# A change to a kernel

A Trainium2 kernel in raw Bass. Each change is traced through the code before it is run; then its result is given, and at the end why.

## The inputs

From the reference program:

~~~python
D_MODEL = 1024
BATCH = 1
SEQ = 256
DEPTH = 2
N_A = DEPTH // 2
N_B = DEPTH - N_A
CONV_W = 3
HEAD_DIM = 64
N_HEADS = D_MODEL // HEAD_DIM
N_KV_HEADS = 4
GROUP = N_HEADS // N_KV_HEADS
WINDOW = 128
BLOCK = 128
ROT_DIM = HEAD_DIM // 4
ROPE_THETA = 500000.0
D_FF = ((8 * D_MODEL // 3 + 255) // 256) * 256
EPS = 1e-6
NEG = -1e30
DEPTH_2 = 1
MLA_HEADS = 8
Q_LORA_RANK = 256
KV_LORA_RANK = 128
QK_NOPE_DIM = 64
QK_ROPE_DIM = 32
V_HEAD_DIM = 64
MLA_SCALE = (QK_NOPE_DIM + QK_ROPE_DIM) ** -0.5
Q_BLOCK = 128
RET_HEADS = 8
RET_HEAD_DIM = 64
RET_CHUNK = 128
D_MIX = MLA_HEADS * V_HEAD_DIM + RET_HEADS * RET_HEAD_DIM
D_FF_2 = 2816
ROPE_THETA_2 = 10000.0
IN_SIZES = (Q_LORA_RANK, KV_LORA_RANK, QK_ROPE_DIM,
            RET_HEADS * RET_HEAD_DIM, RET_HEADS * RET_HEAD_DIM,
            RET_HEADS * RET_HEAD_DIM, RET_HEADS * RET_HEAD_DIM)
D_IN = sum(IN_SIZES)
SPLIT_POINTS = tuple(int(s) for s in np.cumsum(IN_SIZES)[:-1])
_drawn_inputs = setup_inputs
def setup_inputs(seed=0):
    out = dict(first_inputs(seed))
    for name, value in second_inputs(seed + 1).items():
        if name != "x":
            out[name + "_2"] = value
    return out
def setup_inputs(seed=0):
    import zlib
    import numpy as np
    out = dict(_drawn_inputs(seed))
    spreads = {}
    factors = {'b_sinks': 4.022,
     'ffn1_norm_2': 8.0,
     'mix_norm_2': 7.213,
     'q_norm_2': 8.0,
     'kv_norm_2': 8.0,
     'ffn2_norm_2': 23.341}
    for name, (base, spread) in spreads.items():
        noise = np.random.default_rng([zlib.crc32(name.encode()), seed]).standard_normal(out[name].shape)
        drawn = base * np.exp(spread * noise) if base else spread * noise
        out[name] = __import__('jax').numpy.asarray(drawn.astype(out[name].dtype))
    for name, factor in factors.items():
        out[name] = (out[name] * factor).astype(out[name].dtype)
    return out
~~~

## The kernel

This version passes the check below. Parts that the changes do not touch are left out, as marked.

~~~python
import math
from contextlib import ExitStack
import numpy as np
import concourse.bass as bass
from concourse import mybir
F32 = mybir.dt.float32
F32R = mybir.dt.float32r
BF16 = mybir.dt.bfloat16
I32 = mybir.dt.int32
ALU = mybir.AluOpType
ACT = mybir.ActivationFunctionType
AX = mybir.AxisListType
P = 128
D = 1024
KT = D // P
SEQ = 256
EPS = 1e-6
NEG = -1e30
HEADS, KV_HEADS, HD = 16, 4, 64
PAIRS = HEADS // 2
ROT_HALF = 8
MLA_HEADS, NOPE, PE_DIM, QK = 8, 64, 32, 96
Q_RANK, KV_RANK = 256, 128
LATENT = Q_RANK + KV_RANK + PE_DIM
RET_HEADS, RHALF = 8, 32
# ... lines 26 to 28 left out
RAW = 4
EARLY = 4
# ... lines 31 to 58 left out
CONV = 67
FEATS = CONV + 24
C_ID, C_FEATS = 0, 128
C_ROPE = C_FEATS + FEATS
# ... lines 63 to 69 stand in the diff
FILL = {("D", 1): 6, ("T", 1): 7, ("Y10", 2): 8, ("T", 2): 9}
FIRST_BEFORE_TURN = 5
# ... lines 72 to 79 left out
def columns(n, p):
    t, a, first, count, _ = heads_of(n)
# ... lines 82 to 85 left out
def refill(step, freed, n=None):
    for _ in range(len(freed) if n is None else min(n, len(freed))):
        step("R", freed.pop(0), 1, 0)
def walk_block_step(ph, s, shift, step, freed, open_end=None):
    def fill(name):
        if ph.mixer and (name, s) in FILL:
# ... lines 92 to 138 left out
    g, first, last = ph.g_chunk(b), b == 0, b == ph.nb - 1
# ... lines 140 to 176 left out
def walk_phase(eng, ph, step, trips, freed, open_end=None):
# ... lines 178 to 199 left out
    def project(j, t, c):
        step("proj", j, t, c)
        if t == 1:
            freed.append(B_FIRST + 4 * j + c)
# ... lines 204 to 206 left out
    def output(t, kt):
        step("O", t, kt)
        if t == 1:
            freed.append(B_WO + kt)
# ... lines 211 to 280 left out
    for kt in range(3, 6):
# ... lines 282 to 289 left out
    for kt in range(6, 8):
# ... lines 291 to 306 left out
    for kt in range(5, 7):
        output(1, kt)
    refill(step, freed, 4)
def walk_latent(step, freed, open_end):
    def project(i, t, c):
        step("X", i, t, c)
        if t == 1:
            freed.append(C_X[i] + c)
# ... lines 315 to 319 left out
    def output(t, kt):
        step("Oc", t, kt)
        if t == 1:
            freed.append(C_WO + kt)
# ... lines 324 to 326 left out
    refill(step, freed, 1)
    projects(0, 0, range(1, 4))
    walk_prep(step, 1, C_INDEX)
# ... lines 330 to 414 stand in the diff
    step("join", 0, C_INDEX)
    for kt in range(4, 6):
        output(1, kt)
    refill(step, freed, 1)
    walk_prep(step, 0, C_INDEX + 1)
    for kt in range(6, 8):
# ... lines 421 to 425 left out
    freed = []
# ... lines 427 to 455 left out
    parts, rest = [], 2 * math.pi
    for _ in range(5):
# ... lines 458 to 461 left out
def build(nc, x_in, stream, consts_in, table_in, pos_in, posts_in, out):
    with ExitStack() as ctx:
        def sem(name):
            return ctx.enter_context(nc.semaphore(name))
        def rows2(name):
            return [sem(f"{name}{t}") for t in range(2)]
        at = [(nc.sbuf_base + 63) // 64 * 64]
        def place(name, shape, dt, offset=None):
            size = int(np.prod(shape[1:])) * (2 if dt == BF16 else 4)
            if offset is None:
                offset = at[0]
                at[0] += (size + 63) // 64 * 64
            assert offset + size <= nc.sbuf_usable_end, (name, offset + size)
            return nc.alloc_sbuf_tensor_at(name, shape, dt, offset=offset)
# ... lines 476 to 479 left out
        xTh = [place(f"xTh{t}", [P, KT, P], F32R) for t in range(2)]
        xTl = [place(f"xTl{t}", [P, KT, P], F32R) for t in range(2)]
        h = [place(f"h{t}", [P, D], F32) for t in range(2)]
        post = place("post", [P, D], F32)
        junk = [place(f"junk{t}", [P, D], BF16) for t in range(2)]
        consts = place("consts", [P, CONSTS], F32)
# ... lines 486 to 492 left out
        lsum = [place(f"lsum{t}", [P, 16], F32) for t in range(2)]
        lrec = [place(f"lrec{t}", [P, 16], F32) for t in range(2)]
        gn = [place(f"gn{i}", [P, 4, 8], F32) for i in range(2)]
# ... lines 496 to 500 left out
        latTh = place("latTh", [P, 3, P], F32R, actT_at)
        latTl = place("latTl", [P, 3, P], F32R, actT_at + 3 * P * 4)
        union = at[0]
        hg = [place(f"hg{t}", [P, D], F32) for t in range(2)]
        gate = [place(f"gate{t}", [P, 256], F32) for t in range(2)]
# ... lines 506 to 511 left out
        at[0] = union
# ... lines 513 to 521 left out
        at[0] = union
        mqT = place("mqT", [QK, MLA_HEADS, SEQ], F32)
        rqT = place("rqT", [P, 4, SEQ], F32, union)
        rkT = place("rkT", [P, 4, SEQ], F32, union + 4 * SEQ * 4)
        mkT_at = at[0]
# ... lines 527 to 548 stand in the diff
        feats = consts[:, C_FEATS:C_ROPE]
# ... lines 550 to 556 stand in the diff
        pss = [stat[:, 54 + 2 * t:56 + 2 * t] for t in range(2)]
        ss_end = stat[:, 58:59]
        pms = [stat[:, 8 + t:9 + t] for t in range(2)]
        prr = [stat[:, 10 + t:11 + t] for t in range(2)]
        lss = [stat[:, 12 + 2 * t:14 + 2 * t] for t in range(2)]
        lms = [stat[:, 16 + 2 * t:18 + 2 * t] for t in range(2)]
        lrr = [stat[:, 20 + 2 * t:22 + 2 * t] for t in range(2)]
        half_neg = stat[:, 24:32]
# ... lines 565 to 570 left out
        pD = [ctx.enter_context(nc.psum_tensor(f"pD{t}", [P, D], F32)) for t in range(2)]
        pG = [ctx.enter_context(nc.psum_tensor(f"pG{t}", [P, 512], F32)) for t in range(2)]
        pT = [ctx.enter_context(nc.psum_tensor(f"pT{t}", [P, 512], F32)) for t in range(2)]
# ... lines 574 to 592 left out
        halo_zero = sem("halo_zero")
        q_done0 = sem("q_done0")
        qkv_ready, rope_done, qkT_psum = rows2("qkv_ready"), sem("rope_done"), rows2("qkT_psum")
        kqT_act, kqT_dve = rows2("kqT_act"), rows2("kqT_dve")
        s_done, sm_ready, p_ready, pn_ready = sem("s_done"), sem("sm_ready"), sem("p_ready"), sem("pn_ready")
        sink_set = sem("sink_set")
# ... lines 599 to 617 stand in the diff
        ax_ready, e_ready, lg_ready = sem("ax_ready"), sem("e_ready"), sem("lg_ready")
# ... lines 619 to 651 left out
        def x_product(eng, i, t):
            if t == 0:
                eng.wait_ge(x_done0, i + 1)
            else:
                eng.wait_ge(w_freed, C_X[i] + 4)
# ... lines 657 to 688 left out
        def _(pool):
            links = [0]
            def link(ins):
                links[0] += 1
                ins.then_inc(pool_chain, 1)
                pool.wait_ge(pool_chain, links[0])
# ... lines 695 to 758 left out
            def rope(t, part, ph):
# ... lines 760 to 773 left out
                pool.tensor_tensor(b, tmp[2], tmp[3], ALU.add).then_inc(rope_done, 1)
            def S(n, ph):
                for p in range(2):
# ... lines 777 to 780 left out
                    _, _, _, count, keys = heads_of(n)
# ... lines 782 to 795 stand in the diff
                co, si = (x[:, t, :].unsqueeze(1).broadcast_to([P, 8, RHALF]) for x in (cos2, sin2))
                x1, x2 = z[:, :, 0:RHALF], z[:, :, RHALF:HD]
                if t or part:
                    pool.wait_ge(rrope_done[t if part else 0], 1 if part else 2)
                pool.tensor_tensor(ttmp[0][:], x1, co, ALU.mult).then_inc(rot_part, 1)
                pool.tensor_tensor(ttmp[1][:], x2, si, ALU.mult).then_inc(rot_part, 1)
                pool.tensor_tensor(ttmp[2][:], x1, si, ALU.mult).then_inc(rot_part, 1)
                pool.tensor_tensor(ttmp[3][:], x2, co, ALU.mult).then_inc(rot_part, 1)
                pool.wait_ge(rot_part, 4 * (2 * t + part + 1))
                pool.tensor_tensor(x1, ttmp[0][:], ttmp[1][:], ALU.subtract)
                pool.tensor_tensor(x2, ttmp[2][:], ttmp[3][:], ALU.add).then_inc(rrope_done[t], 1)
            def decay(hd, ph):
                pool.wait_ge(dm_exp, 3 * (hd + 1))
                pool.tensor_tensor(dm[hd][:, P:2 * P], dm[hd][:, P:2 * P], dtmp[hd % 2][:], ALU.mult).then_inc(dm_ready, 1)
# ... lines 810 to 816 stand in the diff
                pool.tensor_tensor(rr[0], ms[0], half_neg[:, 0:1], ALU.pow).then_inc(end_r, 1)
                pool.wait_ge(end_r, 1)
# ... lines 819 to 825 stand in the diff
                    steps[name](*args, ph)
            walk(NoLoop(), lambda name, *a, ph=None: None if name in in_loop else step(name, *a, ph=ph))
        @block.scalar
        def _(sc):
# ... lines 830 to 838 left out
            def refill(first, n, shift, ph):
                for c in range(first + RING, first + RING + n):
                    if c < N_CHUNKS:
                        split_high(c + shift * RING, c, shift)
# ... lines 843 to 960 left out
            def PT(n, p, ph):
# ... lines 962 to 965 left out
            def AT(t, a, ph):
                sc.wait_ge(pv_done, 3 * a + (3 if t else 1))
                sc.activation(xTh[t][:, 4 * a:4 * a + 4, :].rearrange("p k r -> p (k r)"),
                              pv_bank(t, a), ACT.Copy).then_inc(aoh_ready[t], 1)
            def X(i, t, c, ph):
                if c == 3 and i < 4:
# ... lines 972 to 974 left out
                    dst = [lat[t][:], rqk[t][:, 0:512], rqk[t][:, 512:1024], rv[t][:]][i]
# ... lines 976 to 995 stand in the diff
                sc.activation(mk[:, :, 0:NOPE], pG[1][:].rearrange("p (a f) -> p a f", a=8), ACT.Copy,
# ... lines 997 to 1008 stand in the diff
                for x in range(2):
# ... lines 1010 to 1027 stand in the diff
                sc.activation(dtmp[hd % 2][:], rel[:, 2 * P:3 * P], ACT.Exp, scale=b).then_inc(dm_exp, 1)
# ... lines 1029 to 1048 stand in the diff
            links = [0]
            def chain(ins):
                links[0] += 1
                return ins.then_inc(ve_chain, 1)
            def joined():
                ve.wait_ge(ve_chain, links[0])
# ... lines 1055 to 1058 left out
            def refill(first, n, shift, ph):
                for c in range(first + RING, first + RING + n):
                    if c < N_CHUNKS:
                        split_low(c + shift * RING, c)
# ... lines 1063 to 1206 left out
            def N(n, ph):
                t, _, _, count, keys = heads_of(n)
                for p in range(2):
# ... lines 1210 to 1213 left out
                    ve.tensor_tensor(unit(pr, n, p, 0), unit(pr, n, p, 0),
                                     lrec[t][:, cols].unsqueeze(2).broadcast_to([P, count, P * keys]), ALU.mult).then_inc(pn_ready, 1)
            def AT(t, a, ph):
                ve.wait_ge(aoh_ready[t], a + 1)
                ve.tensor_tensor(xTl[t][:, 4 * a:4 * a + 4, :].rearrange("p k r -> p (k r)"), pv_bank(t, a),
# ... lines 1219 to 1229 stand in the diff
                chain(ve.tensor_tensor(tmp[2], x1, si, ALU.mult))
                chain(ve.tensor_tensor(tmp[3], x2, co, ALU.mult))
                joined()
                chain(ve.tensor_tensor(x1, tmp[0], tmp[1], ALU.subtract))
                return ve.tensor_tensor(x2, tmp[2], tmp[3], ALU.add)
            def U(t, ph):
                if t == 0:
                    ve.wait_ge(sincos_ready, 2)
                half = PE_DIM // 2
                co, si = (x[:, t, 0:32:2] for x in (cos2, sin2))
                kp = lat[t][:, Q_RANK + KV_RANK:LATENT]
                tmp = [mpT[0][:, i * 128:i * 128 + 128].rearrange("p (a f) -> p a f", a=8) for i in range(4)]
                chain(rotate(kp[:, 0:half], kp[:, half:PE_DIM], co, si, [x[:, 0, :] for x in tmp]))
                joined()
                ve.wait_ge(u_out[t], 4)
                ve.tensor_copy(mk[:, :, NOPE:QK], kp.unsqueeze(1).broadcast_to([P, MLA_HEADS, PE_DIM])).then_inc(mqk_ready[t], 1)
# ... lines 1246 to 1252 stand in the diff
            def MS(v, ph):
                t, j = v // 4, v % 4
                ve.wait_ge(ms_psum, v + 1)
                chain(ve.tensor_reduce(mx[t][:, 2 * j:2 * j + 2], pG[v % 2][:].rearrange("p (x k) -> p x k", x=2), AX.X, ALU.max,
# ... lines 1257 to 1329 stand in the diff
            def three_passes(dst, ah, al, where, n, start, stop):
                hi, lo = w_high[:, where:where + n], w_low[:, where:where + n]
                pe.matmul(dst, ah, hi, start=start, stop=False)
                pe.matmul(dst, ah, lo, start=False, stop=False)
                return pe.matmul(dst, al, hi, start=False, stop=stop)
            def turned(dst, src):
                return pe.transpose(dst, src, ident)
# ... lines 1337 to 1341 left out
            def first(t, kt0, kt1, ph):
# ... lines 1343 to 1515 left out
                    mm.then_inc(x_done0, 1)
            def LAT_(t, ph):
# ... lines 1518 to 1526 stand in the diff
                else:
                    pe.wait_ge(xT_ready[1], xT_base(C_INDEX) + 2)
                for k in range(3):
                    w = C_U + k
                    if t == 0:
                        pe.wait_ge(w_split, w + 1)
                    for half in range(2):
                        if k < 2:
                            mm = three_passes((pG, pT)[half][0][:, 0:384], latTh[:, k, :], latTl[:, k, :], slot(w) + 384 * half, 384,
                                              k == 0, k == 1)
                        else:
                            mm = three_passes((pG, pT)[half][1][:], latTh[:, k, :], latTl[:, k, :], slot(w) + 512 * half, 512, True, True)
                    if t == 1:
                        mm.then_inc(w_freed, 1)
                if t == 0:
                    mm.then_inc(u_done0, 1)
            def MT(t, ph):
                pe.wait_ge(mqk_ready[t], 2)
# ... lines 1545 to 1551 stand in the diff
                    for r in range(2):
                        pe.wait_ge(mqT_ready[r], 2)
                        pe.wait_ge(mkT_ready[r], 2)
                if v >= 2:
                    pe.wait_ge(mp_ready, 2 * (v - 1))
                for x in range(2):
                    hd = 2 * j + x
                    mm = pe.matmul(pG[v % 2][:, SEQ * x:SEQ * (x + 1)], mqT[:, hd, P * t:P * (t + 1)], mkT[:, hd, :],
# ... lines 1560 to 1566 stand in the diff
                    for kt in range(2):
                        mm = turned(pT[v % 2][:, (2 * x + kt) * P:(2 * x + kt + 1) * P], mp[v % 2][:, x, P * kt:P * (kt + 1)])
                mm.then_inc(mpT_psum, 1)
# ... lines 1570 to 1635 stand in the diff
        return ExitStack()
def weight_chunks(w):
    parts = []
# ... lines 1639 to 1653 left out
        parts.extend(found[c] for c in sorted(found))
# ... lines 1655 to 1682 left out
def shape_constants(feats):
# ... lines 1684 to 1691 left out
    i, j = np.arange(P)[:, None], np.arange(P)[None, :]
    c[:, C_MASK:C_MASK + P] = np.where(j > i, 0.0, NEG)
# ... lines 1694 to 1701 stand in the diff
    from concourse.bass_utils import run_bass_kernel_spmd
    w = {k: np.asarray(v) for k, v in inputs.items()}
# ... lines 1704 to 1725 left out
~~~

## The check

Each version is built for the chip and then run in the instruction-level simulator with its race detector on. The run must end, and the outputs must be finite and agree with the reference within bounds. A version can fail by a data race, a semaphore race, a deadlock, NaN or inf, wrong values, a read of memory that it has not written, or a refusal by the build. The simulator fills memory that was never written with NaN and refuses most reads of bytes that still belong to an earlier tile.

## Change 1, to the kernel above

~~~diff
--- before.py
+++ after.py
@@ -63,7 +63,8 @@
 C_MASK = C_ROPE + 32
 C_INV = C_MASK + 2 * P
 C_REL = C_INV + 32
-CONSTS = C_REL + 4 * P
+C_HALF = C_REL + 4 * P
+CONSTS = C_HALF + 2
 T_SINK, T_DECAY, TAB = 0, 16, 32
 def head_at(i, p):
     return (2 * (i // 4) + p) * 4 + i % 4
@@ -330,85 +331,101 @@
     refill(step, freed)
     projects(1, 0)
     step("LAT", 0)
+    step("RROPE", 0, 0)
     refill(step, freed)
     projects(0, 1)
     projects(2, 0)
     step("U", 0)
+    step("RROPE", 0, 1)
     projects(1, 1)
     step("LAT", 1)
     step("MT", 0)
+    step("RROPE", 1, 0)
     projects(2, 1)
     step("U", 1)
+    step("RROPE", 1, 1)
     step("exp_table",)
     freed += [C_U, C_U + 1, C_U + 2]
     projects(3, 0)
+    step("VC", 0)
     step("MT", 1)
-    for t in range(2):
-        for part in range(2):
-            step("RROPE", t, part)
     project(3, 1, 0)
     refill(step, freed, 1)
     step("MS", 0)
     step("ME", 0)
     step("MS", 1)
-    beside = [(3, 1, c) for c in range(1, 4)] + [(4, 0, c) for c in range(4)] + [(4, 1, c) for c in range(4)]
+    beside = [(3, 1, c) for c in range(1, 4)] + [(4, 0, c) for c in range(4)]
     project(*beside.pop(0))
     refill(step, freed, 1)
     for v in range(8):
-        refill(step, freed, 1)
         if v < 7:
             step("ME", v + 1)
+        step("MN", v)
         step("MPT", v)
-        for _ in range(min(1 + v % 2, len(beside))):
+        for _ in range(min(1, len(beside))):
             project(*beside.pop(0))
         if v < 6:
             step("MS", v + 2)
-        refill(step, freed, 1)
-        if v == 6:
-            step("gate", 0)
-        if v == 7:
-            step("RT", 0)
-            step("MAT", 0)
         if v >= 1:
             step("MPV", v - 1)
-        if v == 4:
-            step("MN", 0)
+        if v == 3:
+            step("VC", 1)
+        if 2 <= v < 6:
+            step("decay", v - 2)
+        if v == 6:
+            step("MAT", 0)
+        refill(step, freed, v % 2)
+    step("RT", 0)
+    step("gate", 0)
     step("MPV", 7)
+    project(4, 1, 0)
     step("RT", 1)
-    step("MN", 1)
+    project(4, 1, 1)
+    step("decay", 4)
+    step("decay", 5)
+    step("RS", 0)
+    step("RM", 0)
+    project(4, 1, 2)
+    step("decay", 6)
+    step("RPV", 0)
+    step("RS", 1)
+    step("RM", 1)
+    step("decay", 7)
+    project(4, 1, 3)
+    step("RPV", 1)
+    step("RS", 2)
     step("gate", 1)
-    step("decay", 0)
-    step("decay", 1)
+    step("SQ", 0)
+    step("RM", 2)
+    step("MAT", 1)
     output(0, 0)
-    step("MAT", 1)
-    refill(step, freed)
-    for hd in range(2, 8):
-        step("decay", hd)
+    step("RPV", 2)
+    step("RS", 3)
+    step("RM", 3)
     step("silu",)
-    step("RS", 0)
-    step("RS", 1)
-    for hd in range(8):
-        step("RM", hd)
-        if hd == 0:
-            output(0, 1)
-        step("RPV", hd)
-        if hd < 6:
-            step("RS", hd + 2)
-        if hd == 4:
-            step("GNmean", 0)
+    output(0, 1)
+    step("VAR", 0)
     step("GNvar", 0)
-    step("GNmean", 1)
+    step("RPV", 3)
+    step("SQ", 1)
+    step("GNout", 0)
+    refill(step, freed, 1)
+    output(0, 2)
+    step("VAR", 1)
     step("GNvar", 1)
-    step("GNout", 0)
+    output(0, 3)
     step("GNout", 1)
-    for kt in range(2, 4):
-        output(0, kt)
+    refill(step, freed, 1)
     for kt in range(3):
         output(1, kt)
-    step("RAT", 0)
+    step("GT", 0)
+    step("RY", 0)
     output(1, 3)
-    step("RAT", 1)
-    refill(step, freed)
+    step("GT", 1)
+    step("RY", 1)
+    step("RL", 0)
+    step("RL", 1)
+    refill(step, freed, 2)
     for kt in range(4, 8):
         output(0, kt)
     step("tail", 0, C_INDEX)
@@ -527,22 +544,26 @@
         mkT = place("mkT", [QK, MLA_HEADS, SEQ], F32)
         lat_at = at[0]
         lat = [place(f"lat{t}", [P, LATENT], F32) for t in range(2)]
-        ttmp = [place(f"ttmp{i}", [P, 8, RHALF], F32, lat_at + i * 1024 if i < 3 else None) for i in range(4)]
+        at[0] = lat_at + 4 * P * 8
         mq_at = at[0]
         mq = place("mq", [P, MLA_HEADS, QK], F32)
         mk = place("mk", [P, MLA_HEADS, QK], F32)
-        mo = [place(f"mo{t}", [P, 512], F32, mq_at + t * MLA_HEADS * QK * 4) for t in range(2)]
+        mv_at = at[0]
         mv = [place(f"mv{t}", [P, 512], F32) for t in range(2)]
+        sq = [place(f"sq{i}", [P, 512], F32, mv_at + 2048 * i) for i in range(2)]
+        roS = place("roS", [P, 4, SEQ], F32, lat_at)
         rqk_both = place("rqk", [P, 2, 1024], F32)
         rqk = [rqk_both[:, t, :] for t in range(2)]
         rv = [place(f"rv{t}", [P, 512], F32) for t in range(2)]
         p_at = at[0]
         mp = [place(f"mp{i}", [P, 2, SEQ], F32) for i in range(2)]
-        sd = [place(f"sd{i}", [P, 2, SEQ], F32, p_at + i * 2 * SEQ * 4) for i in range(2)]
         latf = place("latf", [P, 3, P], F32, p_at)
         mpT_at = at[0]
         mpT = [place(f"mpT{i}", [P, 4 * P], F32) for i in range(2)]
-        dm_at = [lat_at, lat_at + 1536] + [mkT_at + 1536 * i for i in range(5)] + [mpT_at + 2048]
+        sd = [place(f"sd{i}", [P, 2, 2, SEQ], F32, p_at + i * 4096) for i in range(2)]
+        yo = [place(f"yo{t}", [P, 512], F32, p_at + 2048 * t) for t in range(2)]
+        ttmp = [place(f"ttmp{i}", [P, 8, RHALF], F32, (p_at + 2048, p_at + 3072, mpT_at + 2048, mpT_at + 3072)[i]) for i in range(4)]
+        dm_at = [mq_at + 1536 * i for i in range(4)] + [mkT_at + 1536 * i for i in range(4)]
         dm = [place(f"dm{i}", [P, 3 * P], F32, dm_at[i]) for i in range(8)]
         dtmp = [place(f"dtmp{i}", [P, P], F32) for i in range(2)]
         ident = consts[:, C_ID:C_ID + P]
@@ -550,7 +571,8 @@
         rope1 = consts[:, C_ROPE:C_ROPE + 32].rearrange("p (t c f) -> p t c f", t=2, c=2)
         mask = consts[:, C_MASK:C_MASK + SEQ]
         inv_freq = consts[:, C_INV:C_INV + 32]
-        rel = consts[:, C_REL:C_REL + 4 * P]
+        rel = consts[:, C_REL:C_HALF]
+        half_mean = consts[:, C_HALF:CONSTS]
         ss = [stat[:, 50 + 2 * t:52 + 2 * t] for t in range(2)]
         ms = [stat[:, 2 + t:3 + t] for t in range(2)]
         rr = [stat[:, 4 + t:5 + t] for t in range(2)]
@@ -599,19 +621,20 @@
         pT_psum, pT_ready, pv_done = sem("pT_psum"), sem("pT_ready"), sem("pv_done")
         aoh_ready, aoT_ready = (rows2(n) for n in ("aoh_ready", "aoT_ready"))
         x_done0, u_done0 = sem("x_done0"), sem("u_done0")
-        x_out, lat_ss, lr_ready = (rows2(n) for n in ("x_out", "lat_ss", "lr_ready"))
-        latT_psum, latf_ready, lath_ready, latT_ready = (rows2(n) for n in ("latT_psum", "latf_ready", "lath_ready", "latT_ready"))
-        u_out, mqk_ready, mT_psum = (rows2(n) for n in ("u_out", "mqk_ready", "mT_psum"))
+        x_out, lat_ss, lr_ready = rows2("x_out"), sem("lat_ss"), sem("lr_ready")
+        latT_psum, latf_ready, lath_ready, latT_ready = (sem(n) for n in ("latT_psum", "latf_ready", "lath_ready", "latT_ready"))
+        u_out, mqk_ready, mT_psum = rows2("u_out"), rows2("mqk_ready"), sem("mT_psum")
         mqT_ready, mkT_ready = rows2("mqT_ready"), rows2("mkT_ready")
         ms_psum, mmax_ready, mp_ready = sem("ms_psum"), sem("mmax_ready"), sem("mp_ready")
         mpT_psum, mpT_ready, mpv_done = sem("mpT_psum"), sem("mpT_ready"), sem("mpv_done")
-        mo_ready = rows2("mo_ready")
+        mn_ready, vm_ready, vc_ready = sem("mn_ready"), sem("vm_ready"), sem("vc_ready")
         rrope_done = rows2("rrope_done")
-        rT_psum, rqT_ready, rkT_ready = rows2("rT_psum"), rows2("rqT_ready"), rows2("rkT_ready")
+        rT_psum, rqT_ready, rkT_ready = sem("rT_psum"), sem("rqT_ready"), sem("rkT_ready")
         dm_exp, dm_ready, rot_part = sem("dm_exp"), sem("dm_ready"), sem("rot_part")
         rs_psum, sd_ready, rpv_done = sem("rs_psum"), sem("sd_ready"), sem("rpv_done")
-        rgate, silu_ready = rows2("rgate"), sem("silu_ready")
-        gn_var, gn_r, ro_ready = sem("gn_var"), sem("gn_r"), sem("ro_ready")
+        rgate, silu_ready = sem("rgate"), sem("silu_ready")
+        gn_var, gn_r, gs_ready = sem("gn_var"), sem("gn_r"), sem("gs_ready")
+        sq_ready, var_psum, ros_ready, yo_ready = sem("sq_ready"), sem("var_psum"), sem("ros_ready"), sem("yo_ready")
         catT_psum, cath_ready, catT_ready = (rows2(n) for n in ("catT_psum", "cath_ready", "catT_ready"))
         trig_ready, sincos_ready = sem("trig_ready"), sem("sincos_ready")
         pool_chain, ve_chain = sem("pool_chain"), sem("ve_chain")
@@ -782,14 +805,14 @@
                     pool.tensor_copy(unit(sm, n, p, 1)[:, :, P * keys:P * keys + 1],
                                      table[:, T_SINK:T_SINK + 16][:, columns(n, p)].unsqueeze(2)).then_inc(sink_set, 1)
             def LAT(t, ph):
-                pool.wait_ge(lat_ss[t], 2)
+                pool.wait_ge(lat_ss, 2 * t + 2)
                 link(pool.tensor_scalar(lms[t][:, 0:1], lss[t][:, 0:1], 1.0 / Q_RANK, EPS, ALU.mult, ALU.add))
                 link(pool.tensor_scalar(lms[t][:, 1:2], lss[t][:, 1:2], 1.0 / KV_RANK, EPS, ALU.mult, ALU.add))
-                pool.tensor_tensor(lrr[t], lms[t], half_neg[:, 0:2], ALU.pow).then_inc(lr_ready[t], 1)
-            def U(t, ph):
-                if t == 1:
-                    pool.wait_ge(latT_psum[1], 1)
-                    pool.wait_ge(mqk_ready[1], 2)
+                pool.tensor_tensor(lrr[t], lms[t], half_neg[:, 0:2], ALU.pow).then_inc(lr_ready, t + 1)
+            def VC(t, ph):
+                pool.wait_ge(vm_ready, t + 1)
+                z = rv[t][:].rearrange("p (a f) -> p a f", f=HD)
+                pool.tensor_tensor(z, z, gn[t][:, 0, :].unsqueeze(2).broadcast_to([P, RET_HEADS, HD]), ALU.subtract).then_inc(vc_ready, 1)
             def RROPE(t, part, ph):
                 pool.wait_ge(x_out[t], 2 + part)
                 z = rqk[t][:, 512 * part:512 * part + 512].rearrange("p (a f) -> p a f", f=HD)
@@ -810,7 +833,6 @@
             def GNvar(part, ph):
                 g = gn[part]
                 pool.wait_ge(gn_var, part + 1)
-                link(pool.tensor_scalar(g[:, 2, :], g[:, 1, :], 1.0 / HD, EPS, ALU.mult, ALU.add))
                 pool.tensor_tensor(g[:, 3, :], g[:, 2, :], half_neg, ALU.pow).then_inc(gn_r, 1)
             def finish(ph):
                 pool.wait_ge(end_m, 1)
@@ -819,7 +841,7 @@
                 pool.tensor_scalar(hg[0][:, 0:512], hg[0][:, 0:512], rr[0], None, ALU.mult).then_inc(out_by_pool, 1)
                 pool.wait_ge(end_m, 2)
                 pool.tensor_tensor(rr[1], ms[1], half_neg[:, 0:1], ALU.pow).then_inc(end_r, 1)
-            steps = {f.__name__: f for f in (start, parts, finish, tail, rope, S, LAT, U, RROPE, decay, GNvar)}
+            steps = {f.__name__: f for f in (start, parts, finish, tail, rope, S, LAT, VC, RROPE, decay, GNvar)}
             in_loop = ("G", "D", "T", "Y", "R")
             def step(name, *args, ph=None):
                 if name in steps:
@@ -976,20 +998,20 @@
                     sc.activation(dst, pD[t][:, 0:LATENT if i == 0 else 512], ACT.Copy, scale=rr[t]).then_inc(x_out[t], 1)
             def LAT(t, ph):
                 sc.wait_ge(x_out[t], 1)
-                sc.activation(junk[t][:, 0:Q_RANK], lat[t][:, 0:Q_RANK], ACT.Square, accum_out=lss[t][:, 0:1]).then_inc(lat_ss[t], 1)
+                sc.activation(junk[t][:, 0:Q_RANK], lat[t][:, 0:Q_RANK], ACT.Square, accum_out=lss[t][:, 0:1]).then_inc(lat_ss, 2 * t + 1)
                 sc.activation(junk[t][:, Q_RANK:Q_RANK + KV_RANK], lat[t][:, Q_RANK:Q_RANK + KV_RANK], ACT.Square,
-                              accum_out=lss[t][:, 1:2]).then_inc(lat_ss[t], 1)
-                sc.wait_ge(latf_ready[t], 1)
+                              accum_out=lss[t][:, 1:2]).then_inc(lat_ss, 2 * t + 1)
+                sc.wait_ge(latf_ready, t + 1)
                 if t == 1:
                     sc.wait_ge(u_done0, 1)
-                sc.activation(latTh[:], latf[:], ACT.Copy).then_inc(lath_ready[t], 1)
+                sc.activation(latTh[:], latf[:], ACT.Copy).then_inc(lath_ready, t + 1)
             def U(t, ph):
                 if t == 1:
                     sc.wait_ge(w_freed, C_U + 3)
-                    sc.wait_ge(mT_psum[0], 2)
+                    sc.wait_ge(mT_psum, 2)
                 else:
                     sc.wait_ge(u_done0, 1)
-                sc.wait_ge(lr_ready[t], 1)
+                sc.wait_ge(lr_ready, t + 1)
                 for half in range(2):
                     sc.activation(mq[:, 4 * half:4 * half + 4, :], (pG, pT)[half][0][:, 0:384].rearrange("p (a f) -> p a f", a=4),
                                   ACT.Copy, scale=lrr[t][:, 0:1]).then_inc(u_out[t], 1)
@@ -997,12 +1019,14 @@
                               scale=lrr[t][:, 1:2]).then_inc(u_out[t], 1)
                 sc.activation(mv[t][:], pT[1][:], ACT.Copy, scale=lrr[t][:, 1:2]).then_inc(u_out[t], 1)
             def MT(t, ph):
-                sc.wait_ge(mT_psum[t], 1)
+                sc.wait_ge(mT_psum, 2 * t + 1)
                 for half in range(2):
                     sc.activation(mqT[:, 4 * half:4 * half + 4, P * t:P * (t + 1)],
                                   (pG, pT)[half][0][0:QK, :].rearrange("p (a r) -> p a r", a=4), ACT.Copy).then_inc(mqT_ready[t], 1)
             def ME(v, ph):
                 t, j = v // 4, v % 4
+                if v == 1:
+                    sc.wait_ge(rrope_done[1], 2)
                 sc.wait_ge(mmax_ready, v + 1)
                 if v >= 2:
                     sc.wait_ge(mpT_psum, v - 1)
@@ -1010,18 +1034,22 @@
                     hd = 2 * j + x
                     sc.activation(mp[v % 2][:, x, :], pG[v % 2][:, SEQ * x:SEQ * (x + 1)], ACT.Exp, bias=negm[t][:, hd:hd + 1],
                                   scale=MLA_SCALE, accum_out=lsum[t][:, hd:hd + 1]).then_inc(mp_ready, 1)
+            def MPT(v, ph):
+                sc.wait_ge(mpT_psum, v + 1)
+                if v >= 2:
+                    sc.wait_ge(mpv_done, v - 1)
+                sc.activation(mpT[v % 2][:], pT[v % 2][:], ACT.Copy).then_inc(mpT_ready, 1)
             def RT(t, ph):
-                sc.wait_ge(rT_psum[t], 1)
+                sc.wait_ge(rT_psum, 2 * t + 1)
                 sc.activation(rqT[:, :, P * t:P * (t + 1)], pG[0][:].rearrange("p (a r) -> p a r", a=4),
-                              ACT.Copy).then_inc(rqT_ready[t], 1)
+                              ACT.Copy).then_inc(rqT_ready, t + 1)
             def decay(hd, ph):
                 f, b = lg[:, hd:hd + 1], lg[:, 8 + hd:9 + hd]
                 if hd == 0:
                     sc.wait_ge(lg_ready, 1)
-                    sc.wait_ge(rrope_done[1], 2)
+                    sc.wait_ge(mT_psum, 4)
+                if hd == 4:
                     sc.wait_ge(ms_psum, 8)
-                if hd == 7:
-                    sc.wait_ge(mpv_done, 8)
                 if hd >= 2:
                     sc.wait_ge(dm_ready, hd - 1)
                 sc.activation(dm[hd][:, P:3 * P], rel[:, 0:2 * P], ACT.Exp, scale=f).then_inc(dm_exp, 1)
@@ -1029,20 +1057,27 @@
                 sc.activation(dm[hd][:, 0:P], rel[:, 3 * P:4 * P], ACT.Exp, scale=b).then_inc(dm_exp, 1)
             def gate_r(t, ph):
                 x_product(sc, 4, t)
-                sc.wait_ge(rT_psum[t], 2)
-                sc.activation(rqk[t][:, 512:1024], pD[t][:, 0:512], ACT.Copy, scale=rr[t]).then_inc(rgate[t], 1)
+                sc.wait_ge(rT_psum, 2 * t + 2)
+                sc.activation(rqk[t][:, 512:1024], pD[t][:, 0:512], ACT.Copy, scale=rr[t]).then_inc(rgate, t + 1)
             def silu(ph):
                 for t in range(2):
-                    sc.wait_ge(rgate[t], 1)
+                    sc.wait_ge(rgate, t + 1)
                 sc.activation(rqk_both[:, :, 512:1024], rqk_both[:, :, 512:1024], ACT.Silu).then_inc(silu_ready, 1)
             def MAT(t, ph):
-                sc.wait_ge(catT_psum[t], 1)
+                x_product(sc, 4, t)
+                sc.wait_ge(mpv_done, 4 * (t + 1))
                 sc.activation(xTh[t][:, 0:4, :].rearrange("p k r -> p (k r)"), pD[t][:, 512:1024], ACT.Copy).then_inc(cath_ready[t], 1)
-            def RAT(t, ph):
-                sc.wait_ge(catT_psum[t], 2)
-                sc.activation(xTh[t][:, 4:8, :].rearrange("p k r -> p (k r)"), pG[t][:], ACT.Copy).then_inc(cath_ready[t], 1)
+            def SQ(part, ph):
+                if part == 0:
+                    sc.wait_ge(mpv_done, 8)
+                sc.wait_ge(rpv_done, 2 * part + 2)
+                sc.activation(sq[part][:], pT[part][:], ACT.Square).then_inc(sq_ready, 1)
+                sc.activation(roS[:, 2 * part:2 * part + 2, :].rearrange("p i r -> p (i r)"), pT[part][:], ACT.Copy).then_inc(ros_ready, 1)
+            def RY(t, ph):
+                sc.wait_ge(yo_ready, t + 1)
+                sc.activation(xTh[t][:, 4:8, :].rearrange("p k r -> p (k r)"), yo[t][:], ACT.Copy).then_inc(cath_ready[t], 1)
             steps = dict(start=start, exp_table=exp_table, fill=fill, R=refill, turn=turn, parts=parts, second=second, finish=finish,
-                         tail=tail, G=G, T=T, Y=Y, proj=proj, QKT=QKT, E=E, PT=PT, AT=AT, X=X, LAT=LAT, U=U, MT=MT, ME=ME, RT=RT, decay=decay, gate=gate_r, silu=silu, MAT=MAT, RAT=RAT)
+                         tail=tail, G=G, T=T, Y=Y, proj=proj, QKT=QKT, E=E, PT=PT, AT=AT, X=X, LAT=LAT, U=U, MT=MT, ME=ME, MPT=MPT, RT=RT, decay=decay, gate=gate_r, silu=silu, MAT=MAT, SQ=SQ, RY=RY)
             walk(sc, lambda name, *a, ph=None: steps[name](*a, ph) if name in steps else None)
         @block.vector
         def _(ve):
@@ -1219,11 +1254,11 @@
                                  xTh[t][:, 4 * a:4 * a + 4, :].rearrange("p k r -> p (k r)").bitcast(F32),
                                  ALU.subtract).then_inc(aoT_ready[t], 1)
             def LAT(t, ph):
-                ve.wait_ge(latT_psum[t], 1)
+                ve.wait_ge(latT_psum, t + 1)
                 g = feats[:, GAIN_LAT:GAIN_LAT + 3].unsqueeze(2).broadcast_to([P, 3, P])
-                ve.tensor_tensor(latf[:], pD[t][:, 512:896].rearrange("p (k r) -> p k r", k=3), g, ALU.mult).then_inc(latf_ready[t], 1)
-                ve.wait_ge(lath_ready[t], 1)
-                ve.tensor_tensor(latTl[:], latf[:], latTh[:].bitcast(F32), ALU.subtract).then_inc(latT_ready[t], 1)
+                ve.tensor_tensor(latf[:], pD[t][:, 512:896].rearrange("p (k r) -> p k r", k=3), g, ALU.mult).then_inc(latf_ready, t + 1)
+                ve.wait_ge(lath_ready, t + 1)
+                ve.tensor_tensor(latTl[:], latf[:], latTh[:].bitcast(F32), ALU.subtract).then_inc(latT_ready, t + 1)
             def rotate(x1, x2, co, si, tmp):
                 chain(ve.tensor_tensor(tmp[0], x1, co, ALU.mult))
                 chain(ve.tensor_tensor(tmp[1], x2, si, ALU.mult))
@@ -1246,7 +1281,7 @@
                 wide = [x.unsqueeze(1).broadcast_to([P, 8, half]) for x in (co, si)]
                 rotate(mq[:, :, NOPE:NOPE + half], mq[:, :, NOPE + half:QK], *wide, tmp).then_inc(mqk_ready[t], 1)
             def MT(t, ph):
-                ve.wait_ge(mT_psum[t], 2)
+                ve.wait_ge(mT_psum, 2 * t + 2)
                 for half in range(2):
                     ve.tensor_copy(mkT[:, 4 * half:4 * half + 4, P * t:P * (t + 1)],
                                    (pG, pT)[half][1][0:QK, :].rearrange("p (a r) -> p a r", a=4)).then_inc(mkT_ready[t], 1)
@@ -1257,73 +1292,59 @@
                                        negate=True))
                 joined()
                 ve.tensor_scalar(negm[t][:, 2 * j:2 * j + 2], mx[t][:, 2 * j:2 * j + 2], MLA_SCALE, None, ALU.mult).then_inc(mmax_ready, 1)
-            def MPT(v, ph):
-                ve.wait_ge(mpT_psum, v + 1)
-                if v >= 2:
-                    ve.wait_ge(mpv_done, v - 1)
-                ve.tensor_copy(mpT[v % 2][:], pT[v % 2][:]).then_inc(mpT_ready, 1)
-            def MN(t, ph):
-                ve.wait_ge(mp_ready, 8 * (t + 1))
-                chain(ve.reciprocal(lrec[t][:, 0:8], lsum[t][:, 0:8]))
+            def MN(v, ph):
+                t, j = v // 4, v % 4
+                ve.wait_ge(mp_ready, 2 * (v + 1))
+                chain(ve.reciprocal(lrec[t][:, 2 * j:2 * j + 2], lsum[t][:, 2 * j:2 * j + 2]))
                 joined()
-                ve.wait_ge(mpv_done, 4 * (t + 1))
-                ve.tensor_tensor(mo[t][:].rearrange("p (a f) -> p a f", f=HD), pD[t][:, 512:1024].rearrange("p (a f) -> p a f", f=HD),
-                                 lrec[t][:, 0:8].unsqueeze(2).broadcast_to([P, 8, HD]), ALU.mult).then_inc(mo_ready[t], 1)
+                ve.tensor_tensor(mp[v % 2][:], mp[v % 2][:], lrec[t][:, 2 * j:2 * j + 2].unsqueeze(2).broadcast_to([P, 2, SEQ]),
+                                 ALU.mult).then_inc(mn_ready, 1)
+            def VC(t, ph):
+                ve.wait_ge(x_out[t], 4)
+                chain(ve.tensor_reduce(gn[t][:, 0, :], rv[t][:].rearrange("p (a f) -> p a f", f=HD), AX.X, ALU.add))
+                joined()
+                ve.tensor_scalar(gn[t][:, 0, :], gn[t][:, 0, :], 1.0 / HD, None, ALU.mult).then_inc(vm_ready, 1)
             def RT(t, ph):
-                ve.wait_ge(rT_psum[t], 2)
-                ve.tensor_copy(rkT[:, :, P * t:P * (t + 1)], pG[1][:].rearrange("p (a r) -> p a r", a=4)).then_inc(rkT_ready[t], 1)
-            def RM(hd, ph):
-                ve.wait_ge(rs_psum, hd + 1)
-                ve.wait_ge(dm_ready, hd + 1)
-                if hd >= 2:
-                    ve.wait_ge(rpv_done, hd - 1)
-                for jt in range(2):
-                    ve.scalar_tensor_tensor(sd[hd % 2][:, jt, :], pG[hd % 2][:, SEQ * jt:SEQ * (jt + 1)], HD ** -0.5,
-                                            dm[hd][:, P * (1 - jt):P * (3 - jt)], ALU.mult, ALU.mult).then_inc(sd_ready, 1)
-            def heads(x):
-                return x.rearrange("p t (a f) -> p t a f", f=HD)
-            def gn_parts(part):
-                return (heads(rqk_both[:, :, 256 * part:256 * part + 256]), heads(rqk_both[:, :, 512 + 256 * part:768 + 256 * part]),
-                        heads(mpT[0][:].rearrange("p (t n) -> p t n", t=2)))
-            def over_heads(part, i):
-                return gn[part][:, i, :].rearrange("p (t a) -> p t a", t=2).unsqueeze(3).broadcast_to([P, 2, 4, HD])
-            def GNmean(part, ph):
-                ro, _, _ = gn_parts(part)
-                ve.wait_ge(rpv_done, 4 * part + 4)
-                chain(ve.tensor_reduce(gn[part][:, 0, :], pT[part][:].rearrange("p (g f) -> p g f", f=HD), AX.X, ALU.add))
-                joined()
-                chain(ve.tensor_scalar(gn[part][:, 0, :], gn[part][:, 0, :], 1.0 / HD, None, ALU.mult))
-                joined()
-                if part == 0:
-                    for t in range(2):
-                        ve.wait_ge(rT_psum[t], 2)
-                chain(ve.tensor_tensor(ro, heads(pT[part][:].rearrange("p (t n) -> p t n", t=2)), over_heads(part, 0), ALU.subtract))
+                ve.wait_ge(rT_psum, 2 * t + 2)
+                ve.tensor_copy(rkT[:, :, P * t:P * (t + 1)], pG[1][:].rearrange("p (a r) -> p a r", a=4)).then_inc(rkT_ready, t + 1)
+            def RM(i, ph):
+                ve.wait_ge(rs_psum, i + 1)
+                if i == 0:
+                    ve.wait_ge(mpT_psum, 8)
+                if i == 1:
+                    ve.wait_ge(mpv_done, 8)
+                if i >= 2:
+                    ve.wait_ge(rpv_done, i - 1)
+                for x in range(2):
+                    ve.wait_ge(dm_ready, 2 * i + x + 1)
+                    for jt in range(2):
+                        ve.scalar_tensor_tensor(sd[i % 2][:, x, jt, :], pG[x][:, SEQ * jt:SEQ * (jt + 1)], HD ** -0.5,
+                                                dm[2 * i + x][:, P * (1 - jt):P * (3 - jt)], ALU.mult, ALU.mult).then_inc(sd_ready, 1)
             def GNvar(part, ph):
-                ro, _, sq = gn_parts(part)
-                joined()
-                if part == 1:
-                    ve.wait_ge(gn_var, 1)
-                chain(ve.tensor_tensor(sq, ro, ro, ALU.mult))
-                joined()
-                ve.tensor_reduce(gn[part][:, 1, :], mpT[0][:].rearrange("p (g f) -> p g f", f=HD), AX.X, ALU.add).then_inc(gn_var, 1)
+                ve.wait_ge(var_psum, part + 1)
+                ve.tensor_scalar(gn[part][:, 2, :], pD[1][:, 8 * part:8 * part + 8], EPS, None, ALU.add).then_inc(gn_var, 1)
             def GNout(part, ph):
-                ro, gated, _ = gn_parts(part)
+                gated = rqk_both[:, :, 512 + 256 * part:768 + 256 * part].rearrange("p t (a f) -> p t a f", f=HD)
+                r = gn[part][:, 3, :].rearrange("p (t a) -> p t a", t=2).unsqueeze(3).broadcast_to([P, 2, 4, HD])
                 ve.wait_ge(silu_ready, 1)
-                chain(ve.tensor_tensor(gated, gated, ro, ALU.mult))
-                joined()
                 ve.wait_ge(gn_r, part + 1)
-                ve.tensor_tensor(ro, gated, over_heads(part, 3), ALU.mult).then_inc(ro_ready, 1)
+                ve.tensor_tensor(gated, gated, r, ALU.mult).then_inc(gs_ready, 1)
+            def RY(t, ph):
+                ve.wait_ge(catT_psum[t], 1)
+                ve.wait_ge(ros_ready, 2)
+                ve.tensor_tensor(yo[t][:].rearrange("p (i r) -> p i r", i=4), roS[:, :, P * t:P * (t + 1)],
+                                 pG[t][:].rearrange("p (i r) -> p i r", i=4), ALU.mult).then_inc(yo_ready, 1)
             def MAT(t, ph):
                 ve.wait_ge(cath_ready[t], 1)
                 ve.tensor_tensor(xTl[t][:, 0:4, :].rearrange("p k r -> p (k r)"), pD[t][:, 512:1024],
                                  xTh[t][:, 0:4, :].rearrange("p k r -> p (k r)").bitcast(F32), ALU.subtract).then_inc(catT_ready[t], 1)
-            def RAT(t, ph):
+            def RL(t, ph):
                 ve.wait_ge(cath_ready[t], 2)
-                ve.tensor_tensor(xTl[t][:, 4:8, :].rearrange("p k r -> p (k r)"), pG[t][:],
+                ve.tensor_tensor(xTl[t][:, 4:8, :].rearrange("p k r -> p (k r)"), yo[t][:],
                                  xTh[t][:, 4:8, :].rearrange("p k r -> p (k r)").bitcast(F32), ALU.subtract).then_inc(catT_ready[t], 1)
             steps = dict(start=start, fill=fill, R=refill, turn=turn, parts=parts, second=second, finish=finish, tail=tail, join=join, G=G, T=T, Y=Y,
-                         rope=rope, QKT=QKT, S=S, N=N, AT=AT, LAT=LAT, U=U, MT=MT, MS=MS, MPT=MPT, MN=MN, RT=RT, RM=RM, GNmean=GNmean, GNvar=GNvar, GNout=GNout,
-                         MAT=MAT, RAT=RAT)
+                         rope=rope, QKT=QKT, S=S, N=N, AT=AT, LAT=LAT, U=U, MT=MT, MS=MS, MN=MN, VC=VC, RT=RT, RM=RM, GNvar=GNvar, GNout=GNout,
+                         MAT=MAT, RY=RY, RL=RL)
             walk(ve, lambda name, *a, ph=None: steps[name](*a, ph) if name in steps else None)
         @block.tensor
         def _(pe):
@@ -1518,9 +1539,9 @@
                 pe.wait_ge(x_out[t], 1)
                 for k in range(3):
                     mm = turned(pD[t][:, 512 + P * k:512 + P * (k + 1)], lat[t][:, P * k:P * (k + 1)])
-                mm.then_inc(latT_psum[t], 1)
+                mm.then_inc(latT_psum, t + 1)
             def U(t, ph):
-                pe.wait_ge(latT_ready[t], 1)
+                pe.wait_ge(latT_ready, t + 1)
                 if t == 1:
                     pe.wait_ge(mqT_ready[0], 2)
                     pe.wait_ge(mkT_ready[0], 2)
@@ -1545,7 +1566,7 @@
                 for i, src in enumerate((mq, mk)):
                     for hd in range(MLA_HEADS):
                         mm = turned((pG, pT)[hd // 4][i][0:QK, hd % 4 * P:(hd % 4 + 1) * P], src[:, hd, :])
-                    mm.then_inc(mT_psum[t], 1)
+                    mm.then_inc(mT_psum, 2 * t + 1)
             def MS(v, ph):
                 t, j = v // 4, v % 4
                 if v == 0:
@@ -1560,7 +1581,7 @@
                                    start=True, stop=True)
                 mm.then_inc(ms_psum, 1)
             def MPT(v, ph):
-                pe.wait_ge(mp_ready, 2 * (v + 1))
+                pe.wait_ge(mn_ready, v + 1)
                 if v >= 2:
                     pe.wait_ge(mpT_ready, v - 1)
                 for x in range(2):
@@ -1570,66 +1591,74 @@
             def MPV(v, ph):
                 t, j = v // 4, v % 4
                 pe.wait_ge(mpT_ready, v + 1)
-                for x in range(2):
-                    hd = 2 * j + x
-                    for kt in range(2):
-                        mm = pe.matmul(pD[t][:, 512 + HD * hd:512 + HD * (hd + 1)], mpT[v % 2][:, (2 * x + kt) * P:(2 * x + kt + 1) * P],
-                                       mv[kt][:, HD * hd:HD * (hd + 1)], start=kt == 0, stop=kt == 1)
+                for kt in range(2):
+                    for x in range(2):
+                        hd = 2 * j + x
+                        mm = pe.matmul(pD[t][HD * x:HD * (x + 1), 512 + P * j:512 + P * (j + 1)], mv[kt][:, HD * hd:HD * (hd + 1)],
+                                       mpT[v % 2][:, (2 * x + kt) * P:(2 * x + kt + 1) * P], start=kt == 0, stop=kt == 1)
                 mm.then_inc(mpv_done, 1)
             def RT(t, ph):
                 pe.wait_ge(rrope_done[t], 2)
                 if t == 0:
                     pe.wait_ge(mp_ready, 16)
                 else:
-                    pe.wait_ge(rqT_ready[0], 1)
-                    pe.wait_ge(rkT_ready[0], 1)
+                    pe.wait_ge(rqT_ready, 1)
+                    pe.wait_ge(rkT_ready, 1)
                 for i in range(2):
                     for k in range(4):
                         mm = turned(pG[i][:, P * k:P * (k + 1)], rqk[t][:, 512 * i + P * k:512 * i + P * (k + 1)])
-                    mm.then_inc(rT_psum[t], 1)
-            def RS(hd, ph):
-                if hd == 0:
-                    pe.wait_ge(rqT_ready[1], 1)
-                    pe.wait_ge(rkT_ready[1], 1)
-                if hd >= 2:
-                    pe.wait_ge(sd_ready, 2 * (hd - 1))
-                part = slice(HD * (hd % 2), HD * (hd % 2) + HD)
+                    mm.then_inc(rT_psum, 2 * t + 1)
+            def RS(i, ph):
+                if i == 0:
+                    pe.wait_ge(rqT_ready, 2)
+                    pe.wait_ge(rkT_ready, 2)
+                else:
+                    pe.wait_ge(sd_ready, 4 * i)
                 for jt in range(2):
-                    mm = pe.matmul(pG[hd % 2][:, SEQ * jt:SEQ * (jt + 1)], rkT[part, hd // 2, P * jt:P * (jt + 1)],
-                                   rqT[part, hd // 2, :], start=True, stop=True)
+                    for x in range(2):
+                        part = slice(HD * x, HD * (x + 1))
+                        mm = pe.matmul(pG[x][:, SEQ * jt:SEQ * (jt + 1)], rkT[part, i, P * jt:P * (jt + 1)], rqT[part, i, :],
+                                       start=True, stop=True)
                 mm.then_inc(rs_psum, 1)
-            def RPV(hd, ph):
-                pe.wait_ge(sd_ready, 2 * (hd + 1))
-                if hd == 0:
+            def RPV(i, ph):
+                pe.wait_ge(sd_ready, 4 * (i + 1))
+                if i == 0:
                     pe.wait_ge(mpT_ready, 8)
-                    pe.wait_ge(x_out[0], 4)
-                    pe.wait_ge(x_out[1], 4)
-                for t in range(2):
-                    dst = pT[hd // 4][:, 256 * t + HD * (hd % 4):256 * t + HD * (hd % 4 + 1)]
-                    for jt in range(2):
-                        mm = pe.matmul(dst, sd[hd % 2][:, jt, P * t:P * (t + 1)],
-                                       rv[jt][:, HD * hd:HD * (hd + 1)], start=jt == 0, stop=jt == 1)
+                    pe.wait_ge(vc_ready, 2)
+                for jt in range(2):
+                    for x in range(2):
+                        hd = 2 * i + x
+                        mm = pe.matmul(pT[i // 2][HD * x:HD * (x + 1), SEQ * (i % 2):SEQ * (i % 2 + 1)], rv[jt][:, HD * hd:HD * (hd + 1)],
+                                       sd[i % 2][:, x, jt, :], start=jt == 0, stop=jt == 1)
                 mm.then_inc(rpv_done, 1)
-            def MAT(t, ph):
-                pe.wait_ge(mo_ready[t], 1)
+            def VAR(part, ph):
+                pe.wait_ge(sq_ready, part + 1)
+                if part == 0:
+                    pe.wait_ge(rgate, 2)
+                for i in range(2):
+                    for t in range(2):
+                        first = 8 * part + 4 * t + 2 * i
+                        mm = pe.matmul(pD[1][:, first:first + 2], sq[part][:, SEQ * i + P * t:SEQ * i + P * (t + 1)], half_mean,
+                                       start=True, stop=True)
+                mm.then_inc(var_psum, 1)
+            def GT(t, ph):
+                pe.wait_ge(gs_ready, 2)
+                pe.wait_ge(sd_ready, 16)
                 for k in range(4):
-                    mm = turned(pD[t][:, 512 + P * k:512 + P * (k + 1)], mo[t][:, P * k:P * (k + 1)])
-                mm.then_inc(catT_psum[t], 1)
-            def RAT(t, ph):
-                pe.wait_ge(ro_ready, 2)
-                for k in range(4):
-                    mm = turned(pG[t][:, P * k:P * (k + 1)], rqk[t][:, P * k:P * (k + 1)])
+                    mm = turned(pG[t][:, P * k:P * (k + 1)], rqk[t][:, 512 + P * k:512 + P * (k + 1)])
                 mm.then_inc(catT_psum[t], 1)
             def Oc(t, kt, ph):
                 if kt == 0:
-                    pe.wait_ge(rgate[t], 1)
+                    pe.wait_ge(rgate, t + 1)
+                    if t == 1:
+                        pe.wait_ge(gn_var, 2)
                 if kt % 4 == 0:
                     pe.wait_ge(catT_ready[t], kt // 4 + 1)
                 if t == 0:
                     pe.wait_ge(w_split, C_WO + kt + 1)
                 out_product(t, kt, C_WO + kt)
             steps = dict(start=start, turn=turn, first=first, G=G, D=Dn, T=T, proj=proj, QKT=QKT, S=S, PT=PT, PV=PV, O=O, X=X, LAT=LAT_,
-                         U=U, MT=MT, MS=MS, MPT=MPT, MPV=MPV, RT=RT, RS=RS, RPV=RPV, MAT=MAT, RAT=RAT, Oc=Oc)
+                         U=U, MT=MT, MS=MS, MPT=MPT, MPV=MPV, RT=RT, RS=RS, RPV=RPV, VAR=VAR, GT=GT, Oc=Oc)
             walk(pe, lambda name, *a, ph=None: steps[name](*a, ph) if name in steps else None)
 class NoLoop:
     def Fori(self, first, last):
@@ -1694,8 +1723,10 @@
     c[:, C_MASK + P:C_MASK + 2 * P] = np.where(j <= i, 0.0, NEG)
     c[:, C_INV:C_INV + 32] = (f32(10000.0) ** (-np.arange(32, dtype=f32) / f32(32)))[None, :]
     dist = j - i
-    c[:, C_REL:C_REL + 4 * P] = np.concatenate(
+    c[:, C_REL:C_HALF] = np.concatenate(
         [np.maximum(dist, 0), dist + P, np.maximum(-dist, 0), P - dist], axis=1)
+    for x in range(2):
+        c[HD * x:HD * (x + 1), C_HALF + x] = 1.0 / HD
     return c
 def kernel(**inputs):
     import concourse.bacc as bacc
~~~

### Trace

1. The hunks in order.
- Constants: `C_HALF` adds two columns to `consts`.
- Walk: RROPE moves earlier, VC, SQ, VAR, GT, RY and RL are new, and MN runs per pair of heads.
- Buffers: `ttmp`, `sd`, `dm`, `sq`, `roS` and `yo` are overlaid anew, and `mo` goes.
- Semaphores: `lat_ss`, `lr_ready`, `latT_psum`, `latf_ready`, `lath_ready`, `latT_ready`, `mT_psum`, `rT_psum`, `rqT_ready`, `rkT_ready` and `rgate` turn from per-row pairs into single counters.
- Pool: LAT wait counts, VC in, U out, GNvar shortened.
- Scalar: LAT, U, MT and RT counts; ME(1) gains a wait; MPT arrives; decay waits change; SQ and RY are new.
- Vector: LAT, MT and RT counts; MN on `mp`; VC, RM, GNvar, GNout, RY, RL.
- Tensor: MPV and RPV produce transposed outputs on 64-partition halves; VAR and GT are new; RS covers two heads.
- Host: `half_mean` is filled with 1/64 per half.

2. Constants. `rel = consts[:, C_REL:C_HALF]` is still 512 wide, and `half_mean` is `[P, 2]`. The host writes rows 0–63 of column 0 and rows 64–127 of column 1 over an array whose initialisation is not printed. VAR uses it as a 128x2 moving operand, giving a per-head mean of squares, which agrees with `+ EPS` in GNvar.

3. Overlays. `lat` takes 2 x 1664 = 3328 bytes, and `at[0] = lat_at + 4096` leaves room for `roS` (4 x 256 x 4 = 4096). `mq` and `mk` take 3072 each, 6144 together, which is exactly four `dm` of 1536. The last four `dm` take 6144 of the 8192 bytes of `mkT`. `sd[0]` covers the two `mp` (4096) and `sd[1]` the two `mpT` (4096). `sq` lies on `mv`, 2048 each. No extent overruns its host.

4. Does `ttmp` collide with `latf` or with `mp`? `latf` ends at `p_at + 1536`, and `ttmp[0]` starts at `p_at + 2048`, so `latf` is clear. `mp[1]` is first written by ME(1), which now has `sc.wait_ge(rrope_done[1], 2)`. `ttmp[2]` and `ttmp[3]` lie on `mpT[1]`, which MPT(1) writes after ME(1) on the same engine. The temporaries of U are in `mpT[0]`, apart from these. The wait in ME closes the question, and it also stands in for the removed Pool U.

5. LAT, the merged counter `lat_ss`. Scalar, both instructions: `.then_inc(lat_ss, 2 * t + 1)`. Pool: `pool.wait_ge(lat_ss, 2 * t + 2)`.
For t = 0 each Square adds 1, so the count goes 0, 1, 2, and Pool waits for 2. That row is right.
For t = 1 each Square adds 3, so the count goes 2, 5, 8, and Pool waits for 4. The first Square already meets 4. The wait therefore covers `lss[1][:, 0:1]` only.

6. What does Pool read behind that wait? The first instruction reads `lss[t][:, 0:1]`, which is covered. The second reads `lss[t][:, 1:2]`, which the second Square writes through `accum_out`. Between them stands only `link`, a wait on Pool's own chain. In LAT(1) Pool has no other wait on Scalar. The `x_out[1]` wait in a later step comes after the read and concerns other data. The Pool read at count 5 and Scalar's accumulator write that raises the count to 8 are unordered. The Trainium skill's overview says that the engines run independently and are ordered only by semaphores, so nothing closes this. It is a data race on one column of `stat`.

7. The other single-increment counters. `latT_psum`, `latf_ready`, `lath_ready`, `latT_ready`, `lr_ready`, `rqT_ready`, `rkT_ready` and `rgate` each get one increment of `t + 1` per row: 1, then 3. Their waits are 1 and 2. The value 2 is reached only by the second row's single increment, so the order holds despite the odd amounts.

8. `mT_psum` has two increments per row: `mm.then_inc(mT_psum, 2 * t + 1)` gives 1, 2, 5, 8. Scalar's MT(1) waits 3, met at 5 by the `mq` turns, which are what it reads. Vector's MT(1) waits `2 * t + 2` = 4, also met at 5, yet it reads `(pG, pT)[half][1]`, the banks of the `mk` turns that raise the count to 8. PE may be writing pG[1] or pT[1] while Vector reads them: a second race, on PSUM banks.

9. `rT_psum` has the same shape: 1, 2, 5, 8. Vector's RT(1) waits 4 and copies `pG[1]` into `rkT`, while the turns i = 1 that write pG[1] end only at 8. `gate_r(1)` overwrites `rqk[1][:, 512:1024]` after the same early wait of 4, and the i = 1 turns read those bytes. Third instance.

10. Could the build object to increments of 2 or 3? The Trainium skill's main page says compute semaphores increment by 1. The printed lines show no builder check of that amount, so the verdict does not rest on it, though a refusal stays possible.

11. Softmax path. MN(v) waits `mp_ready` 2(v+1), scales `mp[v % 2]` and raises `mn_ready`; MPT on PE waits v + 1. At v = 0 these are 2 and 1, at v = 4 they are 10 and 5, at v = 7 they are 16 and 8. ME(v) reuses a slot after `mpT_psum` v − 1, which follows the turn of slot v − 2. The counts agree.

12. Retention. RM(1) writes `sd[1]` over `mpT` after `mpv_done` 8, and RM(0) writes `sd[0]` over `mp` after `mpT_psum` 8. RPV(i) waits `sd_ready` 4(i+1), and RS(i) rewrites pG after 4i. SQ overwrites `mv` after `mpv_done` 8. GT writes pG after `sd_ready` 16. VAR writes pD[1] columns 0–15 after `rgate` 2, met at 3 by the second gate copy. `Oc` for t = 1 waits `gn_var` 2 before writing pD[1] again. These orders hold.

13. Weighing. The increments of `2 * t + 1`, where each of two producers should count once, leave three second-row consumers released by the first producer. The earliest in the walk is LAT(1): Pool's read of `lss[1][:, 1:2]` against Scalar's accumulator write, unordered on every schedule. On a chip values could suffer too, but in the simulator the race is likely met first. Each counter is raised by one engine in its own order, so a data race fits better than a semaphore race. The forecast is a data race.

Verdict before the run: it fails with a data race (chance of passing: 3 in 100).

### Result

The version failed with a data race.

~~~text
RaceCondition: Single-core race (core 0)
READ(stat_63) without proper synchronization with prior op WRITE(stat_63) which is Activation instruction #604, but this READ is only synchronized with Activation instructions through #603.
Prior Instruction I-1795 : ACT Activation out=[dt.bfloat16@junk1_60_set+256:[[1024, 128], [1, 128]], dt.float32@stat_63_set+15:[[64, 128], [1, 1]]] in=[dt.float32@lat1_122_set+256:[[416, 128], [1, 128]], 0, 1, 0] func=ActivationFunctionType.Square  update:S[lat_ss]+=3
Current Instruction I-532 :  PL TensorScalarPtr wait:S[pool_chain]>=83 out=[dt.float32@stat_63_set+19:[[64, 128], [1, 1]]] in=[dt.float32@stat_63_set+15:[[64, 128], [1, 1]], 0.0078125, 0.000001] op0=AluOpType.mult reverse0=False op1=AluOpType.add reverse1=False apply_transpose=False is_tensor_scalar_addr=False is_scalar_tensor_tensor=False is_tensor_tensor_scan=False negate_second_output=False  update:S[pool_chain]++1
~~~

## Trying a fix

Steps 5 and 6 found this fault. Pool's I-532 reads column 15 of `stat`, `lss[1][:, 1:2]`; Activation #604 writes it with `lat_ss` +3, while order reaches only #603. Unit increments are needed, also on `mT_psum` and `rT_psum` (steps 8 and 9), because the waits already count producers.

~~~diff
--- before.py
+++ after.py
@@ -999,7 +999,7 @@
             def LAT(t, ph):
                 sc.wait_ge(x_out[t], 1)
-                sc.activation(junk[t][:, 0:Q_RANK], lat[t][:, 0:Q_RANK], ACT.Square, accum_out=lss[t][:, 0:1]).then_inc(lat_ss, 2 * t + 1)
+                sc.activation(junk[t][:, 0:Q_RANK], lat[t][:, 0:Q_RANK], ACT.Square, accum_out=lss[t][:, 0:1]).then_inc(lat_ss, 1)
                 sc.activation(junk[t][:, Q_RANK:Q_RANK + KV_RANK], lat[t][:, Q_RANK:Q_RANK + KV_RANK], ACT.Square,
-                              accum_out=lss[t][:, 1:2]).then_inc(lat_ss, 2 * t + 1)
+                              accum_out=lss[t][:, 1:2]).then_inc(lat_ss, 1)
                 sc.wait_ge(latf_ready, t + 1)
                 if t == 1:
@@ -1567,5 +1567,5 @@
                     for hd in range(MLA_HEADS):
                         mm = turned((pG, pT)[hd // 4][i][0:QK, hd % 4 * P:(hd % 4 + 1) * P], src[:, hd, :])
-                    mm.then_inc(mT_psum, 2 * t + 1)
+                    mm.then_inc(mT_psum, 1)
             def MS(v, ph):
                 t, j = v // 4, v % 4
@@ -1608,5 +1608,5 @@
                     for k in range(4):
                         mm = turned(pG[i][:, P * k:P * (k + 1)], rqk[t][:, 512 * i + P * k:512 * i + P * (k + 1)])
-                    mm.then_inc(rT_psum, 2 * t + 1)
+                    mm.then_inc(rT_psum, 1)
             def RS(i, ph):
                 if i == 0:
~~~

Each of the three counters now runs 1, 2, 3, 4, so the waits for 2 and 4 cover both producers of a row, and `decay(0)` waiting for `mT_psum` 4 covers the last `mk` turn. No printed wait exceeds 4, so the smaller totals bring no deadlock. Counters raised once per row by `t + 1` still order correctly against waits of 1 and 2. The remaining risk is a hidden fault in the later overlays or in the ring refills, some of whose lines are left out. Chance of passing: 88 in 100.

The patched version failed with a data race.

~~~text
PsumBankConflict: PSUM bank conflict (core 0): PE WRITE(pD1) and the earlier DVE READ(pD1) both use PSUM bank 2, partitions 0-31, and nothing orders them: the earlier instruction is DVE instruction #787 and engine PE is only synchronized with DVE instructions through #786. Two engines may not access one 2048-byte PSUM bank within the same 32-partition quadrant at the same time, reads included and whether or not their bytes overlap (here partitions 0-127 on DVE and 0-127 on PE): the bank is one single-ported RAM per partition and the hardware does not arbitrate. On trn2 the NEFF runs to completion and NRT reports TRAINIUM_NC_ERROR_TYPE_PSUM_COLLISION (NRT_EXEC_COMPLETED_WITH_ERR, code 1004), a colliding read can return corrupted data and a colliding Activation or DVE write is mostly dropped; measured for every pairing of a PE write, an Activation read or write and a DVE read or write in one block, clean across quadrants and across banks. Order the two with a semaphore wait, or put them on different banks. (neuron-cc's scheduler fences such pairs, in a pass concourse does not run; Tile
~~~

### A second try, on top of the first

The first fault is gone, and one that it hid now shows. PE's write to `pD1` is ordered only through DVE #786, and #787 still reads bank 2. Recounted, #787 is `GNvar(0)`: it reads `pD[1][:, 0:8]`. `VAR(1)` then writes columns 8 to 15 of that bank. PE has passed `RPV(3)`, whose `sd_ready` 16 covers `RM(3)`, the last DVE work before `GNvar(0)`, hence #786. `VAR(1)` itself waits only for `sq_ready` 2, and the change's `VAR` waits for `rgate` only at part 0. Disjoint columns do not help, because the bank is the unit. `GNvar(0)` raises `gn_var` to 1 after its read, so `VAR(1)` needs that wait. `Oc` already waits for `gn_var` 2 before reusing the bank. The message is cut after "Tile".

~~~diff
--- before.py
+++ after.py
@@ -1636,4 +1636,6 @@
                 if part == 0:
                     pe.wait_ge(rgate, 2)
+                else:
+                    pe.wait_ge(gn_var, 1)
                 for i in range(2):
                     for t in range(2):
~~~

The wait puts `VAR(1)` after the read of `GNvar(0)`. It cannot deadlock: `GNvar(0)` needs `var_psum` 1, which `VAR(0)` raises earlier on PE, and it precedes `VAR(1)` in the walk. The other printed uses of the `pG`, `pT` and `pD` banks recount as ordered: `RS(0)` by `rqT_ready` and `rkT_ready` 2, the later `RS` by `sd_ready`, `RPV` by `mpT_ready`, `Oc(1)` by `gn_var` 2. What remains is a later fault in left-out lines, or values never compared so far. Chance of passing: 88 in 100.

The patched version passed the check.

The first run shows the `stat` race gone, and the second shows the bank conflict gone. The `mT_psum` and `rT_psum` hunks ran only together with the others, so neither is proven alone, and the patched version was not run on a chip. The absolute number #787 and the target of `Oc(0)` rest on left-out lines, `out_product` among them, so `VAR(1)` and `GNvar(0)` were named from the printed order; the passing run bears that out. The patch cures both faults. It gives up the overlap of `VAR(1)` with `GNvar(0)`'s read. The `t + 1` increments stay, and their waits hold. No further printed place needs mending.

## Why change 1 failed

Two rules decide the case. A wait for a count protects a read only if the count cannot be met before the increment of the last write that the read needs; a wait met later is also safe. Before the change, each row had its own `lat_ss[t]`, raised by 1 twice and awaited at 2.

The second rule is in the Trainium skill's PSUM page: two engines must not use one bank in the same 32-partition quadrant at once, even at different columns. Before the change, the variance was reduced by Vector out of `mpT[0]`, so PE wrote no sums of squares into a bank that Vector was reading.

A chip could read `lss[1][:, 1:2]` before its sum of squares is written and scale row 1's `mk` and `mv` wrongly (not run).

The trace in hindsight. The forecast was right, and steps 5 and 6 decided it.

Step 12's "These orders hold" is true of the orders it lists but misses one: VAR(1) against GNvar(0)'s read in the same bank. The first run after the repair of the counters brought it out.

Step 9's "after the same early wait" omits `x_product(sc, 4, t)`. Its `w_freed` wait likely covers the turns, since project(4, 1, 3) follows RT(1); the increment is left out.

Step 4's "stands in for the removed Pool U" is false: `ttmp` simply left `lat_at`.

The `mT_psum` race of step 8 and the `rT_psum` race on `pG[1]` of step 9 are absent from the patched version; no run reported either by itself. Step 10's doubt is settled: the build accepted `+=3`.

To carry over. When per-row semaphores are merged into one counter, tabulate its value after every increment of every row, and check that no wait can be met before the increment of the last write it must cover, unless another wait orders that write. Where several small results share a PSUM bank and quadrant, also check that the accesses of different engines are ordered even at disjoint columns, such as the next write and the read of the previous result.
